# A change to a kernel

A Trainium2 kernel in raw Bass for eight cores. Each change is traced through the code before it is run; then its result is given, and at the end why.

## The inputs

From the reference program:

~~~python
D_MODEL = 1024
BATCH = 16
SEQ = 256
DEPTH = 2
DEC_BATCH = 4
DEC_SEQ = 1024
PAST_LEN = 512
GRID_W = 64
HEAD_DIM = 64
N_Q_HEADS = D_MODEL // 128
N_KV_HEADS = 2
GROUP = N_Q_HEADS // N_KV_HEADS
WINDOW = 128
ATTN_BLOCK = 128
ROPE_THETA = 10000.0
ROPE_AXIS_DIM = HEAD_DIM // 2
LRU_WIDTH = D_MODEL // 2
LRU_BLOCKS = 8
LRU_BLOCK_DIM = LRU_WIDTH // LRU_BLOCKS
LRU_CONV = 4
LRU_C = 8.0
CONF_WIDTH = D_MODEL // 2
CONF_CONV = 31
N_BRANCH = 3
BRANCH_WIDTH = D_MODEL // 2
Q_WIDTH = N_Q_HEADS * HEAD_DIM
KV_WIDTH = N_KV_HEADS * HEAD_DIM
IN_WIDTH = Q_WIDTH + 2 * KV_WIDTH + LRU_WIDTH + 2 * CONF_WIDTH
IN_SPLITS = (Q_WIDTH, Q_WIDTH + KV_WIDTH, Q_WIDTH + 2 * KV_WIDTH, Q_WIDTH + 2 * KV_WIDTH + LRU_WIDTH)
D_FF = 2816
FFN_CONV = 3
N_MOD = 6
ALPHA = (2 * DEPTH) ** 0.25
BETA = (8 * DEPTH) ** -0.25
LN_EPS = 1e-5
NEG_INF = -1e30
def setup_inputs(seed: int = 0) -> dict:
    key = jax.random.key(seed)
    ks = iter(jax.random.split(key, 48))
    f32 = jnp.float32
    def nrm(shape, scale):
        return jax.random.normal(next(ks), shape, f32) * scale
    u = jax.random.uniform(next(ks), (DEPTH, 2, LRU_WIDTH), f32, 0.9, 0.999)
    a_base = u ** (1.0 / LRU_C)
    lru_lambda = jnp.log(a_base) - jnp.log1p(-a_base)
    D = D_MODEL
    return {
        'x_prompt': nrm((BATCH, SEQ, D), 1.0),
        'x_sample': nrm((DEC_BATCH, DEC_SEQ, D), 1.0),
        'cache_k': nrm((DEC_BATCH, DEPTH, PAST_LEN, N_KV_HEADS, HEAD_DIM), 1.0),
        'cache_v': nrm((DEC_BATCH, DEPTH, PAST_LEN, N_KV_HEADS, HEAD_DIM), 1.0),
        'state_lru': nrm((DEC_BATCH, DEPTH, 2, LRU_WIDTH), 0.5),
        'c': nrm((DEC_BATCH, D), 1.0),
        'c_ctx': nrm((D,), 1.0),
        'w_mod': nrm((DEPTH, D, N_MOD * D), 0.5 * D ** -0.5),
        'b_mod': nrm((DEPTH, N_MOD * D), 0.01),
        'w_in': nrm((DEPTH, D, IN_WIDTH), D ** -0.5),
        'attn_sink': nrm((DEPTH, N_Q_HEADS), 1.0),
        'lru_conv_w': nrm((DEPTH, LRU_CONV, LRU_WIDTH), LRU_CONV ** -0.5),
        'lru_conv_b': nrm((DEPTH, LRU_WIDTH), 0.02),
        'lru_wa': nrm((DEPTH, 2, LRU_BLOCKS, LRU_BLOCK_DIM, LRU_BLOCK_DIM), LRU_BLOCK_DIM ** -0.5),
        'lru_ba': nrm((DEPTH, 2, LRU_WIDTH), 0.02),
        'lru_wx': nrm((DEPTH, 2, LRU_BLOCKS, LRU_BLOCK_DIM, LRU_BLOCK_DIM), LRU_BLOCK_DIM ** -0.5),
        'lru_bx': nrm((DEPTH, 2, LRU_WIDTH), 0.02),
        'lru_lambda': lru_lambda,
        'conf_dw_w': nrm((DEPTH, CONF_CONV, CONF_WIDTH), CONF_CONV ** -0.5),
        'conf_dw_b': nrm((DEPTH, CONF_WIDTH), 0.02),
        'conf_ln_g': 1.0 + nrm((DEPTH, CONF_WIDTH), 0.02),
        'conf_ln_b': nrm((DEPTH, CONF_WIDTH), 0.02),
        'w_branch': nrm((DEPTH, N_BRANCH, BRANCH_WIDTH, D), BRANCH_WIDTH ** -0.5),
        'w_merge': nrm((DEPTH, D, N_BRANCH * D), D ** -0.5),
        'b_merge': nrm((DEPTH, N_BRANCH * D), 0.02),
        'w_out': nrm((DEPTH, D, D), BETA * D ** -0.5),
        'ln1_g': 1.0 + nrm((DEPTH, D), 0.02),
        'ln1_b': nrm((DEPTH, D), 0.02),
        'ffn_w_up': nrm((DEPTH, D, 2 * D_FF), D ** -0.5),
        'ffn_conv_w': nrm((DEPTH, FFN_CONV, 2 * D_FF), FFN_CONV ** -0.5),
        'ffn_conv_b': nrm((DEPTH, 2 * D_FF), 0.02),
        'ffn_w_down': nrm((DEPTH, D_FF, D), BETA * D_FF ** -0.5),
        'ln2_g': 1.0 + nrm((DEPTH, D), 0.02),
        'ln2_b': nrm((DEPTH, D), 0.02),
    }
~~~

## The kernel

This version passes the check below. Parts that the changes do not touch are left out, as marked.

~~~python
from contextlib import ExitStack
import numpy as np
import concourse.bass as bass
import concourse.mybir as mybir
from concourse.bass_utils import run_bass_kernel_spmd
F32 = mybir.dt.float32
BF16 = mybir.dt.bfloat16
AF = mybir.ActivationFunctionType
ALU = mybir.AluOpType
D = 1024
T = 1024
DEPTH = 2
NSEG = 4
SEG = 256
# ... lines 15 to 19 left out
NEGM = -30000.0
NSLOT = 4
# ... lines 22 to 27 left out
for _n, _w in [("bmod", 48), ("lcw", 16), ("lcb", 4), ("lba", 8), ("lbx", 8), ("llam", 8), ("cw", 124),
               ("cb", 4), ("clg", 4), ("clb", 4), ("bm", 24), ("l1g", 8), ("l1b", 8), ("fcw", 132),
               ("fcb", 44), ("l2g", 8), ("l2b", 8), ("sink", 8)]:
# ... lines 31 to 40 stand in the diff
        jl = max(4 * th, kb - 1)
        jh = min(4 * th + 3, kb + 1)
# ... lines 43 to 49 stand in the diff
        _m += 128 * (_jh - _jl + 1)
MASK_COLS = _m
class Sig:
# ... lines 53 to 60 left out
class Ins:
    def __init__(self, ins):
        self.ins = ins
    def then_inc(self, sig, event):
        sig.mark(event)
        if self.ins is not None:
            self.ins.then_inc(sig.sem, sig.step)
class Lane:
# ... lines 69 to 71 left out
    def wait_ge(self, sig, event):
        if self.e is None:
            return
        v = sig.value[event]
        if self.seen.get(sig, 0) < v:
            self.e.wait_ge(sig.sem, v)
            self.seen[sig] = v
    def matmul(self, out, lhsT, rhs, start, stop):
        return Ins(self.e and self.e.matmul(out, lhsT, rhs, start=start, stop=stop))
    def transpose(self, out, in_, identity):
        return Ins(self.e and self.e.transpose(out=out, in_=in_, identity=identity))
    def activation(self, out, in_, func, **kw):
        return Ins(self.e and self.e.activation(out=out, in_=in_, func=func, **kw))
    def tensor_tensor(self, out, in0, in1, op):
        return Ins(self.e and self.e.tensor_tensor(out=out, in0=in0, in1=in1, op=op))
    def tensor_scalar(self, out, in0, scalar1, op0, scalar2=0.0, op1=ALU.add):
        return Ins(self.e and self.e.tensor_scalar(out=out, in0=in0, scalar1=scalar1, scalar2=scalar2, op0=op0, op1=op1))
    def scalar_tensor_tensor(self, out, in0, scalar, in1, op0, op1):
        return Ins(self.e and self.e.scalar_tensor_tensor(out=out, in0=in0, scalar=scalar, in1=in1, op0=op0, op1=op1))
    def tensor_tensor_scan(self, out, data0, data1, initial, op0, op1):
# ... lines 92 to 97 stand in the diff
        return Ins(self.e and self.e.memset(ap, value))
    def dma_start(self, out, in_):
        return Ins(self.e and self.e.dma_start(out=out, in_=in_))
class Banks:
    def __init__(self):
        self.of = {}
        self.again()
    def again(self):
        self.held = {}
# ... lines 107 to 112 stand in the diff
        before = self.held.get(b)
        self.held[b] = group
        self.of[group] = b
        return before
def build_program():
# ... lines 118 to 120 left out
        return nc.dram_tensor(name, list(shape), dt, kind="ExternalInput").ap()
    def dout(name, shape, dt=F32):
        return nc.dram_tensor(name, list(shape), dt, kind="ExternalOutput").ap()
    def sb(name, shape, dt):
        return es.enter_context(nc.sbuf_tensor("sb_" + name, list(shape), dt))
# ... lines 126 to 152 left out
    identb = sb("identb", [128, 128], BF16)
# ... lines 154 to 157 left out
    flag = sb("flag", [128, 1], F32)
    ctxb = sb("ctxb", [128, 1], F32)
# ... lines 160 to 163 left out
    ropec = sb("ropec", [128, T], BF16)
    ropes = sb("ropes", [128, T], BF16)
    maskb = sb("maskb", [128, MASK_COLS], BF16)
    lruw = sb("lruw", [128, 16, 128], BF16)
    lrudg = sb("lrudg", [128, 16, 128], BF16)
    esink = sb("esink", [128, 8], F32)
# ... lines 170 to 173 left out
    attnT = sb("attnT", [128, 4, T], BF16)
    lruT = sb("lruT", [128, 4, T], BF16)
    confT = sb("confT", [128, 4, T], BF16)
    xbpad2 = sb("xbpad", [128, 4 * NSEG * XBP], BF16)
    xbpad = xbpad2[:, :].rearrange("p (c s t) -> p c s t", c=4, s=NSEG)
# ... lines 179 to 183 left out
    psum = es.enter_context(nc.psum_tensor("ps", [128, 8, 512], F32))
# ... lines 185 to 192 left out
    def af32(off, shape):
        n = int(np.prod(shape[1:]))
        return shaped(arena[0:shape[0], off // 4:off // 4 + n], shape[1:])
    def abf(off, shape):
        n = int(np.prod(shape[1:]))
        return shaped(arena_b[0:shape[0], off // 2:off // 2 + n], shape[1:])
    def halves(ap):
        return ap.rearrange("p (s t) -> p s t", s=2)
    def segs(ap):
        return ap.rearrange("p (s t) -> p s t", s=NSEG)
    def tsl(th):
        return slice(th * 512, (th + 1) * 512)
    def V(l, name, col=0, n=1):
        o = _VOFF[name] + col
# ... lines 207 to 227 stand in the diff
    Ab = af32(10240, [128, T])
    Sb = af32(14336, [128, T])
    Ib = af32(18432, [128, T])
# ... lines 231 to 262 left out
    wpos = {}
# ... lines 264 to 266 left out
        wpos[name] = len(wtiles)
# ... lines 268 to 272 left out
    def wt_win(l, j):
        c0, nc_ = WIN_TILES[j]
        wt_add(("win", l, j), [((8, nc_), slice(0, 8), slice(0, nc_), rows(win_d[l, :, c0:c0 + nc_]))])
    for l in range(DEPTH):
# ... lines 277 to 287 stand in the diff
                wt_mod(l + 1, j)
        for n in range(8):
            wt_add(("mg", l, n), [((24, 128), slice(b * 8, b * 8 + 8), slice(0, 128),
# ... lines 291 to 300 left out
    w_end = {}
# ... lines 302 to 305 left out
    def sig(name, step=1):
        sigs.append(Sig(es.enter_context(nc.semaphore(name)), step))
        return sigs[-1]
    ld = {n: sig("ld_" + n, 16) for n in ("ident", "vecs", "cond", "flag", "h0", "ropec", "ropes", "mask", "lruw")}
# ... lines 310 to 314 left out
    st_k = sig("st_k", 16)
    st_v = sig("st_v", 16)
    st_h = sig("st_h", 16)
    st_y = [sig("st_y%d" % i, 16) for i in range(8)]
    grp = sig("grp")
    pv_done = sig("pv_done")
    ln_sum = sig("ln_sum")
    by_act = sig("by_act")
    by_dve = sig("by_dve")
# ... lines 324 to 326 left out
    mod_ok = sig("mod_ok")
    h_ok = sig("h_ok")
    lam_act = sig("lam_act")
    lam_dve = sig("lam_dve")
# ... lines 331 to 340 stand in the diff
    lru_dve = sig("lru_dve")
    fin_ok = sig("fin_ok")
# ... lines 343 to 356 left out
    banks = Banks()
    MODB = 7
    def PB(b):
        return psum[:, b, :]
    def PG(group):
        return psum[:, banks.of[group], :]
    def PG2(group):
        b = banks.of[group]
        return psum[:, b:b + 2, :]
    def PGS(group):
        return PG2(group).rearrange("p b (s t) -> p (b s) t", s=2)
# ... lines 368 to 380 stand in the diff
    def pe_bank(pe, group, b):
        before = banks.take(group, b)
        if before in by_act.value:
            pe.wait_ge(by_act, before)
        if before in by_dve.value:
            pe.wait_ge(by_dve, before)
        return PB(b)
    def pe_pair_at(pe, group, b0):
        for b in (b0, b0 + 1):
            before = banks.held.get(b)
            if before in by_act.value:
                pe.wait_ge(by_act, before)
            if before in by_dve.value:
                pe.wait_ge(by_dve, before)
            banks.held[b] = group
        banks.of[group] = b0
        return psum[:, b0:b0 + 2, :]
    def pe_weights(pe, name):
# ... lines 399 to 427 stand in the diff
            ins.then_inc(grp, ("win", l, cname, th))
# ... lines 429 to 506 stand in the diff
                    ins = pe.matmul(ps, lrudg[:, k * 4 + c, :], xbpad[:, c, 2 * th:2 * th + 2, k:k + SEG],
                                    start=(k == 0), stop=(k == 3))
                ins.then_inc(grp, ("lc", l, c, th))
            for d in range(2):
                for gt in range(2):
                    for th in range(2):
                        pe.wait_ge(ld["lruw"], l)
# ... lines 514 to 529 left out
        ps = pe_bank(pe, ("fin", l), banks.turn())
# ... lines 531 to 534 left out
        ps = [pe_bank(pe, ("ln", l, tag, q), banks.turn()) for q in range(4)]
# ... lines 536 to 542 left out
    def pe_merge(pe, l):
        for n in range(8):
            wg = pe_weights(pe, ("mg", l, n))
            for th in range(2):
                for b in range(3):
                    ps = pe_bank(pe, ("G", l, n, th, b), banks.turn())
                    for kc in range(8):
                        ins = pe.matmul(ps, wg[:, b * 8 + kc, :], hT[:, kc, tsl(th)], start=(kc == 0), stop=(kc == 7))
                    ins.then_inc(grp, ("G", l, n, th, b))
# ... lines 552 to 558 stand in the diff
                        pe.wait_ge(conf_ok, (l, 3))
                    ps = pe_bank(pe, ("P", l, n, th, b), banks.turn())
# ... lines 561 to 565 left out
    def pe_sums(pe, l, tag, th, n):
        idx = th * 8 + n
# ... lines 568 to 576 left out
        for idx in range(16 + LN_LAG):
# ... lines 578 to 591 left out
        group = ("up", l, i, hv)
        if th == 0:
            pe_pair_at(pe, group, 4 * (i % 2) + 2 * hv)
        ps = PG2(group)
        co = hv * 256 + (i % 2) * 128
        for kc in range(8):
# ... lines 598 to 603 left out
        for th in range(2):
# ... lines 605 to 611 left out
        banks.i = 0
# ... lines 613 to 618 left out
        group = ("dn", l, n, th)
        if k0 == 0:
            pe_bank(pe, group, (th * 8 + n) % 4)
        for kc in range(k0, k1):
# ... lines 623 to 638 left out
        for idx in range(16 + LN_LAG):
# ... lines 640 to 681 left out
        for th in range(2):
# ... lines 683 to 691 left out
        idx = th * 8 + n
# ... lines 693 to 698 left out
        ps = PG(("ln", l, tag, th, 0))
# ... lines 700 to 707 left out
    def act_h(act, l, tag, th, c):
# ... lines 709 to 715 left out
        act.activation(hT[:, c, tsl(th)], z, AF.Identity, bias=gb[:, part, 1, c:c + 1],
                       scale=gb[:, part, 0, c:c + 1]).then_inc(h_ok, (l if part else l + 1, part, c, th))
    def act_x(act, l, tag, c):
        act.wait_ge(h_ok, (l, 1, c, 1) if tag == "1" else (l + 1, 0, c, 1))
        g, b_ = ("l1g", "l1b") if tag == "1" else ("l2g", "l2b")
        act.activation(xT[:, c, :], xT[:, c, :], AF.Identity, bias=V(l, b_, c, 1), scale=V(l, g, c, 1)).then_inc(xn_ok, (l, tag, c))
# ... lines 722 to 744 left out
    def act_prelude(act, l):
        act.activation(der[:, 40:48], V(l, "llam", 0, 8), AF.Exp, scale=-1.0).then_inc(lam_act, (l, "exp"))
        act.wait_ge(lam_dve, (l, "plus"))
        act.activation(der[:, 32:40], der[:, 40:48], AF.Ln).then_inc(lam_act, (l, "log"))
        act.activation(esink[:], V(l, "sink", 0, 8), AF.Exp).then_inc(sink_ok, l)
        if l == 0:
            act.wait_ge(mod_ok, (0, "A"))
            for th in range(2):
                act.wait_ge(by_dve, ("xt", 4 * th + 3, 1))
                act.wait_ge(by_act, ("xt", 4 * th + 3, 0))
# ... lines 755 to 798 stand in the diff
            for th in range(2):
                group = ("win", l, "g%d" % c, th)
# ... lines 801 to 803 left out
                act.activation(Sb[:, tsl(th)], PG(group), AF.Sigmoid).then_inc(by_act, group)
            for th in range(2):
                act.wait_ge(grp, ("lc", l, c, th))
                act.activation(xl[:, tsl(th)], PG(("lc", l, c, th)), AF.Identity,
                               bias=V(l, "lcb", c, 1)).then_inc(by_act, ("lc", l, c, th))
            for d in range(2):
# ... lines 810 to 813 left out
                for th in range(2):
                    for gt, dst, o in ((0, Rb, 48), (1, Ib, 56)):
                        group = ("gt", l, c, d, gt, th)
                        act.wait_ge(grp, group)
                        act.activation(dst[:, tsl(th)], PG(group), AF.Tanh, bias=der[:, o + d * 4 + c:o + 1 + d * 4 + c],
                                       scale=0.5).then_inc(by_act, group)
# ... lines 820 to 830 left out
    def act_conf(act, l):
        act.wait_ge(lru_ok, (l, 3))
        act_ln(act, l, "c", 4, lambda c: cvo[:, c, :], lambda c: (by_dve, ("cc", l, c, 1)), LN_EPS)
        for c in range(4):
            act.wait_ge(ln_dve, (l, "c", "norm", c))
            act.activation(confT[:, c, :], cvo[:, c, :], AF.Silu, bias=V(l, "clb", c, 1),
                           scale=V(l, "clg", c, 1)).then_inc(conf_ok, (l, c))
    def act_merge(act, l):
        for n in range(8):
            for th in range(2):
                it = n * 2 + th
                for b in range(3):
# ... lines 843 to 845 left out
                    act.activation(sgb[:, it % 2, b, :], PG(("G", l, n, th, b)), AF.Sigmoid,
                                   bias=V(l, "bm", b * 8 + n, 1)).then_inc(by_act, ("G", l, n, th, b))
# ... lines 848 to 889 left out
        dve.tensor_scalar(der[:, 0:8], modT[:, l, 8:16], 1.0, ALU.add).then_inc(mod_ok, (l, "A"))
# ... lines 891 to 896 left out
    def dve_mod_b(dve, l):
# ... lines 898 to 902 left out
        dve.tensor_scalar(der[:, 16:24], modT[:, l, 32:40], 1.0, ALU.add).then_inc(mod_ok, (l, "sc2"))
        dve.wait_ge(mod_ok, (l, "sc2"))
        dve.tensor_tensor(gb[:, 1, 0, :], der[:, 16:24], V(l, "l1g", 0, 8), ALU.mult)
        dve.tensor_tensor(gb[:, 1, 1, :], der[:, 16:24], V(l, "l1b", 0, 8), ALU.mult).then_inc(mod_ok, (l, "bs2"))
        dve.wait_ge(mod_ok, (l, "bs2"))
        dve.tensor_tensor(gb[:, 1, 1, :], gb[:, 1, 1, :], modT[:, l, 24:32], ALU.add).then_inc(mod_ok, (l, "B"))
    def dve_prelude(dve, l):
        dve.wait_ge(lam_act, (l, "exp"))
        dve.tensor_scalar(der[:, 40:48], der[:, 40:48], 1.0, ALU.add).then_inc(lam_dve, (l, "plus"))
# ... lines 912 to 975 stand in the diff
                dve.wait_ge(by_act, ("win", l, "g%d" % c, th))
                dve.tensor_tensor(upad[:, c, 2 * th:2 * th + 2, 15:15 + SEG], halves(PG(group)), halves(Sb[:, tsl(th)]),
                                  ALU.mult).then_inc(by_dve, group)
            dve.wait_ge(by_dve, ("win", l, "a%d" % c, 1))
            dve.tensor_scalar(upad[:, c, 1:4, 0:15], upad[:, c, 0:3, SEG:SEG + 15], flag[:, 0:1], ALU.mult)
            dve.tensor_scalar(upad[:, c, 0:3, SEG + 15:SEG + 30], upad[:, c, 1:4, 15:30], flag[:, 0:1],
                              ALU.mult).then_inc(uh_ok, (l, c))
# ... lines 983 to 985 left out
            for d in range(2):
# ... lines 987 to 998 left out
                for i, s in enumerate(range(NSEG) if d == 0 else range(NSEG - 1, -1, -1)):
                    lo, hi = s * SEG, (s + 1) * SEG
# ... lines 1001 to 1031 left out
        for th in range(2):
# ... lines 1033 to 1072 left out
        r_ = rstd2[:, th, :]
# ... lines 1074 to 1137 left out
        dve.tensor_scalar(ctxb[:], flag[:], -1.0, ALU.add, -NEGM, ALU.mult).then_inc(consts, "ctxb")
# ... lines 1139 to 1158 left out
    def pool_weights(pool, upto):
        while pool.tile <= min(upto, len(wtiles) - 1):
            i = pool.tile
            if i >= NSLOT:
                pool.wait_ge(grp, w_end.get(i - NSLOT))
            for shape, ks, ns, src in wtiles[i]:
                pool.dma_start(slot_view(i % NSLOT, *shape)[:, ks, ns], src).then_inc(w_in[i % NSLOT], i)
            pool.tile = i + 1
    def pool_use(pool, name, ahead=NSLOT - 1):
# ... lines 1168 to 1174 stand in the diff
            ins = pool.tensor_scalar(cdg[:, c % 2, k, :], identb[:], V(l, "cw", k * 4 + c, 1), ALU.mult)
        ins.then_inc(cdg_ok, (l, c))
    def pool_program(pool):
        pool.tile = 0
        pool_weights(pool, NSLOT - 1)
        pool.dma_start(ropec[:], ropec_d).then_inc(ld["ropec"], 0)
        pool.dma_start(ropes[:], ropes_d).then_inc(ld["ropes"], 0)
        pool.dma_start(maskb[:], maskb_d).then_inc(ld["mask"], 0)
# ... lines 1183 to 1185 left out
        pool.wait_ge(ld["vecs"], 0)
        for l in range(DEPTH):
            if l > 0:
                pool.wait_ge(grp, ("fin", l - 1))
# ... lines 1190 to 1204 stand in the diff
            pool.memset(upad[:, :, 3, SEG + 15:SEG + 30], 0.0).then_inc(pads, (l, "u", 1))
            for i in range(16):
                ins = pool.tensor_scalar(lrudg[:, i, :], identb[:], V(l, "lcw", i, 1), ALU.mult)
            ins.then_inc(lrudg_ok, l)
            for g in range(2):
# ... lines 1210 to 1225 stand in the diff
            for j in range(2):
                pool_use(pool, ("out", l, j))
            for c in range(NFF):
# ... lines 1229 to 1238 left out
    def sp_program(sp):
        sp.dma_start(ident[:], ident_d).then_inc(ld["ident"], 0)
        sp.dma_start(vecs[:], vecs_d.rearrange("l p n -> p l n")).then_inc(ld["vecs"], 0)
        sp.dma_start(condt[:], cond_d).then_inc(ld["cond"], 0)
        sp.dma_start(flag[:], flag_d).then_inc(ld["flag"], 0)
        sp.dma_start(h0t[:], h0_d).then_inc(ld["h0"], 0)
        for tb in range(8):
            sp.dma_start(XIN[tb], x_d[tb * 128:(tb + 1) * 128, :]).then_inc(xin_in[tb], 0)
        for l in range(DEPTH):
            sp.wait_ge(h_ok, (l, 0, 7, 1))
# ... lines 1249 to 1257 stand in the diff
        for tb in range(8):
            sp.wait_ge(by_act, ("yt", tb, 0))
            sp.wait_ge(by_dve, ("yt", tb, 1))
            sp.dma_start(y_d[tb * 128:(tb + 1) * 128, :], YT[tb]).then_inc(st_y[tb], 0)
        for l in range(DEPTH):
            sp.wait_ge(st_k, l)
            sp.wait_ge(st_v, l)
            sp.wait_ge(st_h, l)
# ... lines 1266 to 1293 left out
def _rope_tables(active):
    c = np.ones((128, T), np.float32)
    s = np.zeros((128, T), np.float32)
    if active:
# ... lines 1298 to 1301 left out
        for p in range(128):
# ... lines 1303 to 1308 left out
            c[p] = np.cos(ang)
            s[p] = -np.sin(ang) if jj < 16 else np.sin(ang)
# ... lines 1311 to 1318 stand in the diff
            off = MASK_OFF[(th, kb)]
            for j in range(jl, jh + 1):
                q = np.arange(128)[None, :]
                if sample:
                    ok = np.abs((kb * 128 + k) - (j * 128 + q)) <= 128
                else:
# ... lines 1325 to 1336 stand in the diff
    cols = []
# ... lines 1338 to 1357 stand in the diff
            c = int(name[2])
            cols.append(768 + c * 128 + np.arange(128))
# ... lines 1360 to 1365 left out
    cols = np.concatenate(cols)
# ... lines 1367 to 1404 left out
        sh[k] = np.ascontiguousarray(np.asarray(inp[k], np.float32))
    return sh
def make_in_maps(inp):
    sh = _prep_shared(inp)
    xs = np.asarray(inp["x_sample"], np.float32)
    xp = np.asarray(inp["x_prompt"], np.float32)
    ck = np.asarray(inp["cache_k"], np.float32)
# ... lines 1412 to 1420 left out
    for core in range(8):
# ... lines 1422 to 1459 left out
    for core in range(8):
# ... lines 1461 to 1472 left out
~~~

## The check

Each version is built for the chip and then run in the instruction-level simulator with its race detector on. The run must end, and the outputs must be finite and agree with the reference within bounds. A version can fail by a data race, a semaphore race, a deadlock, NaN or inf, wrong values, a read of memory that it has not written, or a refusal by the build. The simulator fills memory that was never written with NaN and refuses most reads of bytes that still belong to an earlier tile.

## Change 1, to the kernel above

~~~diff
--- before.py
+++ after.py
@@ -31,10 +31,11 @@
     _VOFF[_n] = _o
     _o += _w
 NV = _o
-WIN_CHUNKS = ["q0", "qp0", "q1", "qp1", "q2", "qp2", "q3", "qp3", "kA", "kAp", "kB", "kBp",
-              "v", "xb0", "xb1", "xb2", "xb3", "a0", "g0", "a1", "g1", "a2", "g2", "a3", "g3"]
+WIN_CHUNKS = ["kA", "v", "q0", "q1", "q2", "q3", "xb0", "xb1", "xb2", "xb3",
+              "a0", "g0", "a1", "g1", "a2", "g2", "a3", "g3"]
 NWIN = len(WIN_CHUNKS) * 128
-WIN_TILES = [(0, 512), (512, 512), (1024, 512), (1536, 128), (1664, 512), (2176, 512), (2688, 512)]
+WIN_TILES = [(0, 512), (512, 256), (768, 512), (1280, 512), (1792, 512)]
+SWAP16 = list(range(16, 32)) + list(range(16))
 def band_tiles(th):
     out = []
     for kb in range(max(0, 4 * th - 1), min(8, 4 * th + 5)):
@@ -43,7 +44,7 @@
         out.append((kb, jl, jh))
     return out
 MASK_OFF = {}
-_m = 512
+_m = 0
 for _th in range(2):
     for (_kb, _jl, _jh) in band_tiles(_th):
         MASK_OFF[(_th, _kb)] = _m
@@ -92,6 +93,8 @@
         return Ins(self.e and self.e.tensor_tensor_scan(out=out, data0=data0, data1=data1, initial=initial, op0=op0, op1=op1))
     def tensor_copy(self, out, in_):
         return Ins(self.e and self.e.tensor_copy(out=out, in_=in_))
+    def stream_shuffle(self, out, in_, mask):
+        return Ins(self.e and self.e.stream_shuffle(out=out, in_=in_, mask=mask))
     def reciprocal(self, out, in_):
         return Ins(self.e and self.e.reciprocal(out=out, in_=in_))
     def memset(self, ap, value):
@@ -107,6 +110,10 @@
         self.i = 0
     def turn(self):
         b = self.i % 7
+        self.i += 1
+        return b
+    def turn8(self):
+        b = self.i % 8
         self.i += 1
         return b
     def take(self, group, b):
@@ -207,21 +214,22 @@
         return vecs[:, l, o:o + n]
     XIN = [af32(i * 4096, [128, 1024]) for i in range(8)]
     qT = abf(0, [128, 4, T])
-    kz = abf(8192, [128, 4, T])
-    ktok = af32(16384, [128, 8, 128])
-    vtok = af32(20480, [128, 8, 128])
-    vaug = abf(24576, [128, 4, 8, 128])
-    ckf = af32(32768, [128, 4, 128])
-    cksf = af32(34816, [128, 4, 128])
-    ckz = abf(36864, [128, 4, 512])
-    cvaug = abf(40960, [128, 4, 4, 128])
-    NPT = 4
-    vraw = af32(45056, [128, T])
-    pt = abf(45056, [128, NPT, 512])
-    kraw = af32(49152, [128, T])
-    rd = af32(49152, [128, 2, 512])
-    rt1 = af32(53248, [128, 2, 512])
-    rt2 = af32(57344, [128, 2, 512])
+    kT = abf(8192, [128, 2, T])
+    ckT = abf(12288, [128, 2, 512])
+    NPT = 6
+    pt = [abf(16384 + i * 2048, [128, 2, 512]) for i in range(NPT)]
+    kraw = af32(16384, [128, T])
+    vraw = af32(20480, [128, T])
+    vaug = abf(28672, [128, 4, 8, 128])
+    cvaug = abf(36864, [128, 4, 4, 128])
+    ktok = af32(40960, [128, 8, 128])
+    vtok = af32(45056, [128, 8, 128])
+    ckf = af32(49152, [128, 4, 128])
+    cksf = af32(51200, [128, 4, 128])
+    rsh = (af32(14336, [128, 512]), af32(55296, [128, 512]))
+    rt1 = (af32(53248, [128, 512]), af32(57344, [128, 512]))
+    rd = af32(57344, [128, 512])
+    ob = af32(59392, [128, 512])
     xl = af32(0, [128, T])
     xlb = abf(4096, [128, T])
     Rb = af32(6144, [128, T])
@@ -277,11 +285,11 @@
         if l == 0:
             for j in range(4):
                 wt_mod(0, j)
-        for j in range(4):
+        for j in range(3):
             wt_win(l, j)
         for j in range(4, 12):
             wt_mod(l, j)
-        for j in range(4, 7):
+        for j in range(3, 5):
             wt_win(l, j)
         if l + 1 < DEPTH:
             for j in range(4):
@@ -331,10 +339,13 @@
     sink_ok = sig("sink_ok")
     lrudg_ok = sig("lrudg_ok")
     pads = sig("pads")
-    zeros = sig("zeros")
+    ones_ok = sig("ones_ok")
+    vaug_ok = sig("vaug_ok")
+    rope_ok = sig("rope_ok")
     rot_ok = sig("rot_ok")
     rd_ok = sig("rd_ok")
     xbh_ok = sig("xbh_ok")
+    attn_ok = sig("attn_ok")
     uh_ok = sig("uh_ok")
     xlb_ok = sig("xlb_ok")
     lru_act = sig("lru_act")
@@ -368,13 +379,13 @@
     def two(ap):
         return ap.rearrange("p (b t) -> p b t", b=2)
     att_tiles = []
-    for h in range(8):
+    for c in range(4):
         for th in range(2):
             tl = [("ctx", kc, 0, 0) for kc in range(4)] + [("band",) + bt for bt in band_tiles(th)]
             for ti, t_ in enumerate(tl):
-                att_tiles.append((h, th, ti, len(tl), t_))
+                att_tiles.append((c, th, ti, len(tl), t_))
     NT = len(att_tiles)
-    LAG = 3
+    LAG = 5
     LN_LAG = 3
     Z_AT = {"1": (0, 0, 0, 2, 1, 2, 1, 2), "2": (0, 0, 0, 2, 3, 3, 0, 0)}
     YT_AT = {14: (0, 1), 15: (2, 3)}
@@ -399,29 +410,29 @@
         i = wpos[name]
         pe.wait_ge(w_in[i % NSLOT], i)
         return wview(name)
-    def pe_mod(pe, l, j):
+    def pe_mod(pe, l, j, n4s=range(4)):
         wv = pe_weights(pe, ("mod", l, j))
         pe.wait_ge(scond_ok, 0)
-        if j == 0 and l > 0:
-            pe.wait_ge(mod_ok, (l - 1, "B"))
-            pe_bank(pe, ("mod", l, j), MODB)
-        elif j == 4:
-            pe.wait_ge(mod_ok, (l, "A"))
+        if n4s[0] == 0 and j == 0:
+            pe_bank(pe, ("mod", l, "A"), MODB)
+        elif n4s[0] == 0 and j == 4:
+            pe_bank(pe, ("mod", l, "B"), MODB)
         ps = PB(MODB)
-        for n4 in range(4):
+        for n4 in n4s:
             col = j * 4 + n4
             for kc in range(8):
                 ins = pe.matmul(ps[:, col:col + 1], wv[:, kc, n4 * 128:(n4 + 1) * 128], scond[:, kc:kc + 1],
                                 start=(kc == 0), stop=(kc == 7))
-        ins.then_inc(grp, ("mod", l, j))
-        w_end[wpos[("mod", l, j)]] = ("mod", l, j)
-    def pe_win(pe, l, cname, ths=(0, 1)):
+        if n4s[-1] == 3:
+            ins.then_inc(grp, ("mod", l, j))
+            w_end[wpos[("mod", l, j)]] = ("mod", l, j)
+    def pe_win(pe, l, cname, ths=(0, 1), turn=banks.turn):
         col = WIN_CHUNKS.index(cname) * 128
         j = [i for i, (c0, n_) in enumerate(WIN_TILES) if c0 <= col < c0 + n_][0]
         off = col - WIN_TILES[j][0]
         wv = pe_weights(pe, ("win", l, j))
         for th in ths:
-            ps = pe_bank(pe, ("win", l, cname, th), banks.turn())
+            ps = pe_bank(pe, ("win", l, cname, th), turn())
             for kc in range(8):
                 pe.wait_ge(h_ok, (l, 0, kc, th))
                 ins = pe.matmul(ps, wv[:, kc, off:off + 128], hT[:, kc, tsl(th)], start=(kc == 0), stop=(kc == 7))
@@ -429,78 +440,78 @@
         w_end[wpos[("win", l, j)]] = ("win", l, cname, 1)
     def pe_attn_in(pe, l):
         for th in range(2):
-            for cname in WIN_CHUNKS[:13]:
-                pe_win(pe, l, cname, (th,))
+            for cname in WIN_CHUNKS[:10]:
+                pe_win(pe, l, cname, (th,), banks.turn8)
         for name, raw in (("k", kraw), ("v", vraw)):
             for th in range(2):
                 pe.wait_ge(by_act, ("win", l, "kA" if name == "k" else "v", th))
-                ps = pe_bank(pe, ("tok", l, name, th), banks.turn())
+                ps = pe_bank(pe, ("tok", l, name, th), banks.turn8())
                 for q in range(4):
                     blk = th * 4 + q
                     ins = pe.transpose(ps[:, q * 128:(q + 1) * 128], raw[:, blk * 128:(blk + 1) * 128], ident[:])
                 ins.then_inc(grp, ("tok", l, name, th))
         for vi, (sig_, src) in enumerate(((ck_in, ckf), (cks_in, cksf))):
             pe.wait_ge(sig_, l)
-            ps = pe_bank(pe, ("ck", l, vi), banks.turn())
+            ps = pe_bank(pe, ("ck", l, vi), banks.turn8())
             for kc in range(4):
                 ins = pe.transpose(ps[:, kc * 128:(kc + 1) * 128], src[:, kc, :], ident[:])
             ins.then_inc(grp, ("ck", l, vi))
     def pe_scores(pe, l, gi):
-        h, th, ti, ntl, (kind, kb, jl, jh) = att_tiles[gi]
-        c, g, e_ = h // 2, h // 4, h % 2
+        c, th, ti, ntl, (kind, kb, jl, jh) = att_tiles[gi]
+        g = c // 2
         pe.wait_ge(rot_ok, (l, "q%d" % c, th))
-        ps = pe_bank(pe, ("S", l, gi), gi % 4)
+        ps = pe_pair_at(pe, ("S", l, gi), 2 * (gi % 2))
+        ver = [0 if e_ == g else 1 for e_ in range(2)]
+        own = [slice(64 * e_, 64 * e_ + 64) for e_ in range(2)]
         if kind == "ctx":
-            pe.wait_ge(zeros, (l, 1, 1))
             pe.wait_ge(by_act, ("ck", l, 1))
-            ins = pe.matmul(ps, ckz[:, g * 2 + e_, kb * 128:(kb + 1) * 128], qT[:, c, tsl(th)], start=True, stop=True)
+            for e_ in range(2):
+                ins = pe.matmul(ps[:, e_, :], ckT[own[e_], ver[e_], kb * 128:(kb + 1) * 128], qT[own[e_], c, tsl(th)],
+                                start=True, stop=True)
         else:
-            pe.wait_ge(zeros, (l, 0, 1))
-            pe.wait_ge(rot_ok, (l, "kB", 1))
+            pe.wait_ge(rot_ok, (l, "kA", 1))
+            pe.wait_ge(ld["mask"], 0)
             n = (jh - jl + 1) * 128
             mo = MASK_OFF[(th, kb)]
-            pe.wait_ge(ld["mask"], 0)
-            pe.matmul(ps[:, 0:n], kz[:, g * 2 + e_, kb * 128:(kb + 1) * 128], qT[:, c, jl * 128:(jh + 1) * 128],
-                      start=True, stop=False)
-            ins = pe.matmul(ps[:, 0:n], identb[:], maskb[:, mo:mo + n], start=False, stop=True)
+            for e_ in range(2):
+                pe.matmul(ps[:, e_, 0:n], kT[own[e_], ver[e_], kb * 128:(kb + 1) * 128], qT[own[e_], c, jl * 128:(jh + 1) * 128],
+                          start=True, stop=False)
+            for e_ in range(2):
+                ins = pe.matmul(ps[:, e_, 0:n], identb[:], maskb[:, mo:mo + n], start=False, stop=True)
         ins.then_inc(grp, ("S", l, gi))
     def pe_values(pe, l, gi):
-        h, th, ti, ntl, (kind, kb, jl, jh) = att_tiles[gi]
-        e_, g = h % 2, h // 4
-        if ti == 0:
-            pe_bank(pe, ("O", l, h, th), 4 + (h * 2 + th) % 2)
-        ps = PG(("O", l, h, th))
+        c, th, ti, ntl, (kind, kb, jl, jh) = att_tiles[gi]
+        g = c // 2
         if kind == "ctx":
-            pe.wait_ge(zeros, (l, 3, 1))
+            pe.wait_ge(ones_ok, (l, "ctx", 1))
             pe.wait_ge(cv_in, l)
-            vv, q0, q1 = cvaug[:, g * 2 + e_, kb, :], 0, 512
+            q0, q1 = 0, 512
         else:
-            pe.wait_ge(zeros, (l, 2, 1))
-            pe.wait_ge(by_dve, ("tok", l, "v", 1))
-            pe.wait_ge(by_act, ("tok", l, "v", 1))
-            vv, q0, q1 = vaug[:, g * 2 + e_, kb, :], jl * 128 - th * 512, (jh + 1) * 128 - th * 512
+            pe.wait_ge(vaug_ok, (l, 1))
+            q0, q1 = jl * 128 - th * 512, (jh + 1) * 128 - th * 512
         pe.wait_ge(by_act, ("S", l, gi))
-        ins = pe.matmul(ps[:, q0:q1], vv, pt[:, gi % NPT, 0:q1 - q0], start=(ti == 0), stop=(ti == ntl - 1))
-        ins.then_inc(pv_done, (l, gi))
+        for e_ in range(2):
+            group = ("O", l, c, th, e_)
+            if ti == 0:
+                pe_bank(pe, group, 4 + (2 * (c * 2 + th) + e_) % 3)
+            vv = cvaug[:, g * 2 + e_, kb, :] if kind == "ctx" else vaug[:, g * 2 + e_, kb, :]
+            ins = pe.matmul(PG(group)[:, q0:q1], vv, pt[gi % NPT][:, e_, 0:q1 - q0], start=(ti == 0), stop=(ti == ntl - 1))
+            ins.then_inc(pv_done, (l, gi, e_))
     def pe_attn(pe, l):
-        modj = 4
         for gi in range(NT + LAG):
             if gi < NT:
                 pe_scores(pe, l, gi)
-                h, th, ti = att_tiles[gi][:3]
-                if ti == 0 and th == 1 and modj < 12:
-                    pe_mod(pe, l, modj)
-                    modj += 1
+                c, th, ti = att_tiles[gi][:3]
+                if ti % 2 == 1:
+                    pe_mod(pe, l, 4 + 2 * c + th, (ti // 2,))
             if gi >= LAG:
                 pe_values(pe, l, gi - LAG)
     def pe_lru(pe, l):
         for c in range(4):
-            pe_win(pe, l, "xb%d" % c)
-        for c in range(4):
             pe_win(pe, l, "a%d" % c)
             pe_win(pe, l, "g%d" % c)
             for th in range(2):
-                pe.wait_ge(xbh_ok, (l, c))
+                pe.wait_ge(xbh_ok, l)
                 pe.wait_ge(pads, (l, "xb", 1)); pe.wait_ge(lrudg_ok, l)
                 ps = pe_bank(pe, ("lc", l, c, th), banks.turn())
                 for k in range(4):
@@ -552,7 +563,7 @@
                 wb = pe_weights(pe, ("br", l, n))
                 for b, src in ((0, attnT), (1, lruT), (2, confT)):
                     if b == 0:
-                        pe.wait_ge(by_dve, ("O", l, 7, 1))
+                        pe.wait_ge(attn_ok, (l, 3, 1))
                     elif b == 1:
                         pe.wait_ge(lru_ok, (l, 3))
                     else:
@@ -755,44 +766,43 @@
                 for c in range(8):
                     act.activation(hT[:, c, tsl(th)], xT[:, c, tsl(th)], AF.Identity, bias=modT[:, 0, c:c + 1],
                                    scale=der[:, c:c + 1]).then_inc(h_ok, (0, 0, c, th))
-        else:
-            for c in range(8):
-                act_x(act, l - 1, "2", c)
+    def act_attn_in(act, l, th):
+        act.wait_ge(grp, ("win", l, "kA", th))
+        act.activation(kraw[:, tsl(th)], PG(("win", l, "kA", th)), AF.Copy).then_inc(by_act, ("win", l, "kA", th))
+        act.wait_ge(grp, ("win", l, "v", th))
+        act.activation(vraw[:, tsl(th)], PG(("win", l, "v", th)), AF.Copy).then_inc(by_act, ("win", l, "v", th))
+        for c in range(4):
+            group = ("win", l, "xb%d" % c, th)
+            act.wait_ge(grp, group)
+            act.activation(xbpad[:, c, 2 * th:2 * th + 2, 2:2 + SEG], halves(PG(group)), AF.Copy).then_inc(by_act, group)
     def act_attn(act, l):
         for th in range(2):
-            act.wait_ge(grp, ("win", l, "kA", th))
-            act.wait_ge(by_dve, ("win", l, "kA", th))
-            act.activation(kraw[:, tsl(th)], PG(("win", l, "kA", th)), AF.Copy).then_inc(by_act, ("win", l, "kA", th))
-            act.wait_ge(grp, ("win", l, "v", th))
-            act.activation(vraw[:, tsl(th)], PG(("win", l, "v", th)), AF.Copy).then_inc(by_act, ("win", l, "v", th))
-        for th in range(2):
-            act.wait_ge(by_dve, ("tok", l, "v", th))
-            for g in range(2):
-                src = PG(("tok", l, "v", th)).rearrange("p (q t) -> p q t", q=4)[:, :, g * 64:(g + 1) * 64]
-                act.activation(vaug[:, g * 2, th * 4:(th + 1) * 4, 0:64], src, AF.Copy).then_inc(by_act, ("tok", l, "v", th))
-        for vi, (lo, hi) in enumerate(((0, 3), (2, 1))):
+            act_attn_in(act, l, th)
+        for name, tok in (("k", ktok), ("v", vtok)):
+            for th in range(2):
+                group = ("tok", l, name, th)
+                act.wait_ge(grp, group)
+                act.activation(tok[:, th * 4:(th + 1) * 4, :], PG(group).rearrange("p (q t) -> p q t", q=4),
+                               AF.Copy).then_inc(by_act, group)
+        for vi in range(2):
             act.wait_ge(grp, ("ck", l, vi))
-            ps = PG(("ck", l, vi))
-            act.activation(ckz[0:64, lo, :], ps[0:64, :], AF.Copy).then_inc(by_act, ("ck", l, vi))
-            act.activation(ckz[64:128, hi, :], ps[64:128, :], AF.Copy).then_inc(by_act, ("ck", l, vi))
+            act.activation(ckT[:, vi, :], PG(("ck", l, vi)), AF.Copy).then_inc(by_act, ("ck", l, vi))
         for gi in range(NT):
             kind, kb, jl, jh = att_tiles[gi][4]
             act.wait_ge(grp, ("S", l, gi))
             if gi >= NPT:
-                act.wait_ge(pv_done, (l, gi - NPT))
-            ps = PG(("S", l, gi))
+                act.wait_ge(pv_done, (l, gi - NPT, 1))
+            ps = PG2(("S", l, gi))
             if kind == "ctx":
                 act.wait_ge(consts, "ctxb")
-                act.activation(pt[:, gi % NPT, :], ps, AF.Exp, scale=0.125, bias=ctxb[:, 0:1]).then_inc(by_act, ("S", l, gi))
+                act.activation(pt[gi % NPT], ps, AF.Exp, scale=0.125, bias=ctxb[:, 0:1]).then_inc(by_act, ("S", l, gi))
             else:
                 n = (jh - jl + 1) * 128
-                act.activation(pt[:, gi % NPT, 0:n], ps[:, 0:n], AF.Exp, scale=0.125).then_inc(by_act, ("S", l, gi))
+                act.activation(pt[gi % NPT][:, :, 0:n], ps[:, :, 0:n], AF.Exp, scale=0.125).then_inc(by_act, ("S", l, gi))
     def act_lru(act, l):
-        for c in range(4):
-            for th in range(2):
-                group = ("win", l, "xb%d" % c, th)
-                act.wait_ge(grp, group)
-                act.activation(xbpad[:, c, 2 * th:2 * th + 2, 2:2 + SEG], halves(PG(group)), AF.Copy).then_inc(by_act, group)
+        if l > 0:
+            for c in range(8):
+                act_x(act, l - 1, "2", c)
         act.wait_ge(st_k, l)
         act.wait_ge(st_v, l)
         for c in range(4):
@@ -912,64 +922,56 @@
         dve.wait_ge(lam_act, (l, "log"))
         dve.tensor_scalar(der[:, 32:40], der[:, 32:40], -4.0, ALU.mult).then_inc(lam_dve, (l, "lam"))
         dve.tensor_scalar(der[:, 48:64], V(l, "lba", 0, 16), 0.5, ALU.mult).then_inc(lam_dve, (l, "half"))
-    def dve_rope(dve, l, base, th, before):
-        g0, g1 = ("win", l, base, th), ("win", l, base[0] + "p" + base[1] if base[0] == "q" else base + "p", th)
-        t1, t2 = rt1[:, th, :], rt2[:, th, :]
-        if before is not None:
-            dve.wait_ge(rot_ok, (l, before, th))
-        dve.wait_ge(grp, g0)
-        dve.tensor_tensor(t1, PG(g0), ropec[:, tsl(th)], ALU.mult).then_inc(by_dve, g0)
-        dve.wait_ge(grp, g1)
-        dve.tensor_tensor(t2, PG(g1), ropes[:, tsl(th)], ALU.mult).then_inc(by_dve, g1)
-        dve.wait_ge(by_dve, g1)
-        if base[0] == "q":
-            dve.tensor_tensor(qT[:, int(base[1]), tsl(th)], t1, t2, ALU.add).then_inc(rot_ok, (l, base, th))
+    def dve_rope(dve, l, name, th):
+        group = ("win", l, name, th)
+        t1, sh = rt1[th], rsh[th]
+        dve.wait_ge(grp, group)
+        dve.stream_shuffle(sh, PG(group), SWAP16).then_inc(rope_ok, (l, name, th, "shuffle"))
+        dve.tensor_tensor(t1, PG(group), ropec[:, tsl(th)], ALU.mult).then_inc(by_dve, group)
+        dve.wait_ge(rope_ok, (l, name, th, "shuffle"))
+        dve.tensor_tensor(sh, sh, ropes[:, tsl(th)], ALU.mult).then_inc(rope_ok, (l, name, th, "sin"))
+        dve.wait_ge(by_dve, group)
+        dve.wait_ge(rope_ok, (l, name, th, "sin"))
+        if name == "kA":
+            dve.tensor_tensor(kT[0:64, 1, tsl(th)], t1[64:128, :], sh[64:128, :], ALU.add)
+            dve.tensor_tensor(kT[64:128, 1, tsl(th)], t1[0:64, :], sh[0:64, :], ALU.add)
+            dve.tensor_tensor(kT[:, 0, tsl(th)], t1, sh, ALU.add).then_inc(rot_ok, (l, name, th))
         else:
-            lo, hi = (0, 3) if base == "kA" else (2, 1)
-            dve.tensor_tensor(kz[0:64, lo, tsl(th)], t1[0:64, :], t2[0:64, :], ALU.add)
-            dve.tensor_tensor(kz[64:128, hi, tsl(th)], t1[64:128, :], t2[64:128, :], ALU.add).then_inc(rot_ok, (l, base, th))
+            dve.tensor_tensor(qT[:, int(name[1]), tsl(th)], t1, sh, ALU.add).then_inc(rot_ok, (l, name, th))
+        dve.wait_ge(rot_ok, (l, name, th))
     def dve_attn(dve, l):
         dve.wait_ge(ld["ropec"], 0)
         dve.wait_ge(ld["ropes"], 0)
         for th in range(2):
-            before = None
-            for base in ("q0", "q1", "q2", "q3", "kA", "kB"):
-                dve_rope(dve, l, base, th, before)
-                before = base
-        for name, tok in (("k", ktok), ("v", vtok)):
-            for th in range(2):
-                group = ("tok", l, name, th)
-                dve.wait_ge(grp, group)
-                src = PG(group).rearrange("p (q t) -> p q t", q=4)
-                dve.tensor_copy(tok[:, th * 4:(th + 1) * 4, :], src).then_inc(by_dve, group)
-                if name == "v":
-                    for g in range(2):
-                        dve.tensor_copy(vaug[:, g * 2 + 1, th * 4:(th + 1) * 4, 64:128],
-                                        src[:, :, g * 64:(g + 1) * 64]).then_inc(by_dve, group)
+            for name in ("kA", "q0", "q1", "q2", "q3"):
+                dve_rope(dve, l, name, th)
+        dve.wait_ge(ld["flag"], 0)
+        dve.wait_ge(by_act, ("win", l, "xb3", 1))
+        dve.tensor_scalar(xbpad[:, :, 1:4, 0:2], xbpad[:, :, 0:3, SEG:SEG + 2], flag[:, 0:1], ALU.mult)
+        dve.tensor_scalar(xbpad[:, :, 0:3, SEG + 2:SEG + 3], xbpad[:, :, 1:4, 2:3], flag[:, 0:1], ALU.mult).then_inc(xbh_ok, l)
         gi = -1
-        for h in range(8):
+        for c in range(4):
             for th in range(2):
                 gi += 4 + len(band_tiles(th))
-                c, e_, par = h // 2, h % 2, (h * 2 + th) % 2
-                own = slice(e_ * 64, e_ * 64 + 64)
-                oth = slice(64 - e_ * 64, 128 - e_ * 64)
-                r_ = rd[own, par, :]
-                ps = PG(("O", l, h, th))
-                dve.wait_ge(pv_done, (l, gi))
                 dve.wait_ge(sink_ok, l)
-                dve.tensor_scalar(r_, ps[oth, :], esink[own, h:h + 1], ALU.add).then_inc(rd_ok, (l, h, th, 0))
-                dve.wait_ge(rd_ok, (l, h, th, 0))
-                dve.reciprocal(r_, r_).then_inc(rd_ok, (l, h, th, 1))
-                dve.wait_ge(rd_ok, (l, h, th, 1))
-                dve.tensor_tensor(attnT[own, c, tsl(th)], ps[own, :], r_, ALU.mult).then_inc(by_dve, ("O", l, h, th))
+                if (c, th) != (0, 0):
+                    dve.wait_ge(attn_ok, (l, c if th else c - 1, 1 - th))
+                for e_ in range(2):
+                    group = ("O", l, c, th, e_)
+                    own = slice(e_ * 64, e_ * 64 + 64)
+                    oth = slice(64 - e_ * 64, 128 - e_ * 64)
+                    ps = PG(group)
+                    dve.wait_ge(pv_done, (l, gi, e_))
+                    dve.tensor_scalar(rd[own, :], ps[oth, :], esink[own, 2 * c + e_:2 * c + e_ + 1], ALU.add).then_inc(rd_ok, (l, c, th, e_))
+                    dve.tensor_copy(ob[own, :], ps[own, :]).then_inc(by_dve, group)
+                dve.wait_ge(rd_ok, (l, c, th, 1))
+                dve.reciprocal(rd, rd).then_inc(rd_ok, (l, c, th, 2))
+                dve.wait_ge(rd_ok, (l, c, th, 2))
+                dve.wait_ge(by_dve, ("O", l, c, th, 1))
+                dve.tensor_tensor(attnT[:, c, tsl(th)], ob, rd, ALU.mult).then_inc(attn_ok, (l, c, th))
     def dve_lru(dve, l):
         dve.wait_ge(ld["flag"], 0)
         dve.wait_ge(ld["h0"], 0)
-        for c in range(4):
-            dve.wait_ge(by_act, ("win", l, "xb%d" % c, 1))
-            dve.tensor_scalar(xbpad[:, c, 1:4, 0:2], xbpad[:, c, 0:3, SEG:SEG + 2], flag[:, 0:1], ALU.mult)
-            dve.tensor_scalar(xbpad[:, c, 0:3, SEG + 2:SEG + 3], xbpad[:, c, 1:4, 2:3], flag[:, 0:1],
-                              ALU.mult).then_inc(xbh_ok, (l, c))
         for c in range(4):
             for th in range(2):
                 group = ("win", l, "a%d" % c, th)
@@ -1168,7 +1170,7 @@
         pool_weights(pool, wpos[name] + ahead)
     def pool_cdg(pool, l, c):
         if c < 2:
-            pool.wait_ge(pv_done, (l, NT - 1))
+            pool.wait_ge(pv_done, (l, NT - 1, 1))
         else:
             pool.wait_ge(grp, ("cc", l, c - 2, 1))
         for k in range(31):
@@ -1190,15 +1192,9 @@
             pool.dma_start(lruw[:], lruw_d[l]).then_inc(ld["lruw"], l)
             pool.wait_ge(h_ok, (l, 0, 7, 1))
             for e_ in range(2):
-                pool.memset(kz[64 * e_:64 * e_ + 64, 1 - e_::2, :], 0.0).then_inc(zeros, (l, 0, e_))
-                pool.wait_ge(zeros, (l, 0, e_))
+                pool.memset(cvaug[:, e_::2, :, 64 - 64 * e_:128 - 64 * e_], 1.0).then_inc(ones_ok, (l, "ctx", e_))
             for e_ in range(2):
-                pool.memset(ckz[64 * e_:64 * e_ + 64, 1 - e_::2, :], 0.0).then_inc(zeros, (l, 1, e_))
-                pool.wait_ge(zeros, (l, 1, e_))
-            for e_ in range(2):
-                pool.memset(cvaug[:, e_::2, :, 64 - 64 * e_:128 - 64 * e_], 1.0).then_inc(zeros, (l, 3, e_))
-            for e_ in range(2):
-                pool.memset(vaug[:, e_::2, :, 64 - 64 * e_:128 - 64 * e_], 1.0).then_inc(zeros, (l, 2, e_))
+                pool.memset(vaug[:, e_::2, :, 64 - 64 * e_:128 - 64 * e_], 1.0).then_inc(ones_ok, (l, "band", e_))
             pool.memset(xbpad[:, :, 0, 0:2], 0.0).then_inc(pads, (l, "xb", 0))
             pool.memset(xbpad[:, :, 3, SEG + 2:SEG + 3], 0.0).then_inc(pads, (l, "xb", 1))
             pool.memset(upad[:, :, 0, 0:15], 0.0).then_inc(pads, (l, "u", 0))
@@ -1210,16 +1206,23 @@
                 for e_ in range(2):
                     pool.dma_start(cvaug[:, g * 2 + e_, :, e_ * 64:(e_ + 1) * 64],
                                    cv_d[l][:, g * 64:(g + 1) * 64].rearrange("(k p) n -> p k n", p=128)).then_inc(cv_in, l)
-            for j in range(4):
+            for j in range(3):
                 pool_use(pool, ("win", l, j))
-            for j in range(4, 12):
+            pool_use(pool, ("mod", l, 4))
+            for th in range(2):
+                pool.wait_ge(by_act, ("tok", l, "v", th))
+                for g in range(2):
+                    for e_ in range(2):
+                        ins = pool.tensor_copy(vaug[:, g * 2 + e_, th * 4:(th + 1) * 4, e_ * 64:(e_ + 1) * 64],
+                                               vtok[:, th * 4:(th + 1) * 4, g * 64:(g + 1) * 64])
+                ins.then_inc(vaug_ok, (l, th))
+            for j in range(5, 12):
                 pool_use(pool, ("mod", l, j))
             pool_cdg(pool, l, 0)
             pool_cdg(pool, l, 1)
-            for j in range(4, 7):
+            for j in range(3, 5):
                 pool_use(pool, ("win", l, j))
-                if j >= 5:
-                    pool_cdg(pool, l, j - 3)
+                pool_cdg(pool, l, j - 1)
             for n in range(8):
                 pool_use(pool, ("mg", l, n))
                 pool_use(pool, ("br", l, n), NSLOT - 2)
@@ -1249,9 +1252,9 @@
             sp.dma_start(ckf, ck_d[l].rearrange("(k p) n -> p k n", p=128)).then_inc(ck_in, l)
             sp.dma_start(cksf[:, :, 0:64], ck_d[l][:, 64:128].rearrange("(k p) n -> p k n", p=128)).then_inc(cks_in, l)
             sp.dma_start(cksf[:, :, 64:128], ck_d[l][:, 0:64].rearrange("(k p) n -> p k n", p=128)).then_inc(cks_in, l)
-            sp.wait_ge(by_dve, ("tok", l, "k", 1))
+            sp.wait_ge(by_act, ("tok", l, "k", 1))
             sp.dma_start(nk_d[l].rearrange("(b p) n -> p b n", p=128), ktok).then_inc(st_k, l)
-            sp.wait_ge(by_dve, ("tok", l, "v", 1))
+            sp.wait_ge(by_act, ("tok", l, "v", 1))
             sp.dma_start(nv_d[l].rearrange("(b p) n -> p b n", p=128), vtok).then_inc(st_v, l)
             sp.wait_ge(by_act, ("fin", l))
             sp.dma_start(nh_d[l], fint[:, :]).then_inc(st_h, l)
@@ -1311,8 +1314,6 @@
     return c, s
 def _mask_table(sample):
     m = np.zeros((128, MASK_COLS), np.float32)
-    if not sample:
-        m[:, 0:512] = NEGM
     k = np.arange(128)[:, None]
     for th in range(2):
         for (kb, jl, jh) in band_tiles(th):
@@ -1325,12 +1326,6 @@
                     ok = np.broadcast_to(np.array(kb // 2 == j // 2), (128, 128))
                 m[:, off + (j - jl) * 128: off + (j - jl + 1) * 128] = np.where(ok, 0.0, NEGM)
     return m
-def _partner(cols64):
-    cols64 = np.asarray(cols64)
-    idx = np.arange(64)
-    j = idx % 32
-    p = np.where(j < 16, idx + 16, idx - 16)
-    return cols64[p]
 def _prep_shared(inp):
     sh = {}
     w_in = np.asarray(inp["w_in"], np.float32)
@@ -1338,20 +1333,11 @@
     qc = lambda h: np.arange(h * 64, (h + 1) * 64)
     kc = lambda g: 512 + np.arange(g * 64, (g + 1) * 64)
     for name in WIN_CHUNKS:
-        if name.startswith("qp"):
-            c = int(name[2])
-            cols.append(np.concatenate([_partner(qc(2 * c)), _partner(qc(2 * c + 1))]))
-        elif name.startswith("q"):
+        if name.startswith("q"):
             c = int(name[1])
             cols.append(np.concatenate([qc(2 * c), qc(2 * c + 1)]))
         elif name == "kA":
             cols.append(np.concatenate([kc(0), kc(1)]))
-        elif name == "kB":
-            cols.append(np.concatenate([kc(1), kc(0)]))
-        elif name == "kAp":
-            cols.append(np.concatenate([_partner(kc(0)), _partner(kc(1))]))
-        elif name == "kBp":
-            cols.append(np.concatenate([_partner(kc(1)), _partner(kc(0))]))
         elif name == "v":
             cols.append(640 + np.arange(128))
         elif name.startswith("xb"):
~~~

### Trace

1. Hunks in order.
 - `WIN_CHUNKS`, `WIN_TILES`: 18 chunks in 5 tiles; partner and kB chunks leave; `SWAP16` is new. `MASK_OFF` starts at 0.
 - `stream_shuffle` and `turn8` (banks 0 to 7) are added.
 - Arena: kT, ckT, six `pt` pairs, kraw, vraw, vaug, cvaug, ktok, vtok, rsh, rt1, rd and ob get new offsets.
 - Weight order: 3 win tiles, mod 4 to 11, then 2 win tiles.
 - Signals `ones_ok`, `vaug_ok`, `rope_ok` and `attn_ok` replace `zeros`. `att_tiles` go per head pair; `LAG = 5`.
 - PE: `pe_mod` by quarter, scores in bank pairs, O in banks 4 to 6, xb moved early.
 - ACT: copies kA, v, xb, tok and ck; `act_x` moves to `act_lru`.
 - DVE: rope by shuffle, one xb halo, paired normalisation. Pool: vaug copies. SP: waits on `by_act`. Host: columns and mask.

2. Host and tiles. 18*128 = 2304, and the last tile is (1792, 512), ending at 2304. Tile 0 holds kA, v, q0, q1; tile 1 q2, q3; tile 2 xb0 to xb3; tiles 3 and 4 the a/g pairs. No chunk straddles a tile. `SWAP16` sends j to j+16 or j-16 inside 32 partitions, which equals the old `_partner`, and `ropes` still carries the sign. Closed.

3. Arena bytes: qT 0-8192, kT to 12288, ckT to 14336, rsh[0] to 16384, pt 16384-28672 (6*2048), vaug to 36864, cvaug to 40960, ktok to 45056, vtok to 49152, ckf to 51200, cksf to 53248, rt1[0] to 55296, rsh[1] to 57344, rt1[1]/rd to 59392, ob to 61440. The old top was also 61440. Intended overlaps are pt over kraw/vraw and rd over rt1[1]. ACT waits `grp, ("tok", l, name, th)` for all four transposes before its first exp, so kraw and vraw have been read. rd follows `dve.wait_ge(rot_ok, (l, name, th))`. The lines that place cdg and the later LRU buffers are left out, so their overlap with the new ktok/vtok cannot be settled.

4. Weight slots. Let win0 be at w. `pool_use(("mod", l, 4))` loads up to w+6, whose wait is on w+2, the end of xb3; PE reaches that without vaug. Pool then waits `by_act, ("tok", l, "v", th)`, produced without Pool. Loading w+7 needs mod 4, finished at gi = 7, while band values start at PE step 9; the vaug copies precede that Pool wait. `pool_cdg` 2 and 3 run with two further tiles already loaded, as before. No cycle.

5. Mod quarters. Each `band_tiles` gives 5 tiles, so each (c, th) has 9; NT = 72. Odd ti = 1, 3, 5, 7 give n4 = 0, 1, 2, 3, and j = 4+2c+th runs 4 to 11. Bank 7 is now also used by `turn8`. Can a win matmul overwrite mod A before its read? Each win matmul waits `h_ok`, which for l = 0 follows `act.wait_ge(mod_ok, (0, "A"))`; that orders it. Before mod B, `pe_bank` waits for the holder, a win, tok or ck group marked in `by_act` or `by_dve`. The explicit wait on `mod_ok (l-1, "B")` is gone; the call site of `dve_mod_b` is left out, so this order rests on unseen lines.

6. Scores. gi = 0 takes banks 0,1; gi = 1 banks 2,3; gi = 2 banks 0,1 after `by_act ("S", l, 0)`. For c = 0, g = 0: e_ = 0 uses version 0 (kv0 at partitions 0-63), and e_ = 1 uses version 1 (kv0 at 64-127), written by `kT[64:128, 1, ...]` from `t1[0:64]`. For c = 2, g = 1: e_ = 0 uses version 1, kv1 at 0-63. Both correct; the swapped cksf matches. The two K=64 matmuls lie on different row tiles but in different banks.

7. Values. ACT at gi waits `pv_done (gi-6, 1)`; PE at step gi computes values gi-5. Exp of gi-2 needs values gi-8, issued at step gi-3, so there is no deadlock. O banks go 4,5 / 6,4 / 5,6; the last pair (index 14, 15) takes 6, 4. Reuse waits on `by_dve` of the old group, placed on the ob copy after the sum read. DVE ends at gi = 8, 17, ..., 71, the right last tiles. The `attn_ok` wait guards rd and ob: (0,1) waits (0,0), (1,0) waits (0,1).

8. vaug. Pool memsets one half and copies the other from vtok after ACT wrote it; PE waits `vaug_ok (l, 1)`. cvaug ones: `ones_ok (l, "ctx", 1)`. Each is SBUF to SBUF, legal on Pool.

9. xb. ACT's copies follow `grp`; DVE waits `by_act (..., "xb3", 1)`, the last of eight. The halo writes columns 0:2 and SEG+2 and reads SEG:SEG+2 and 2:3; disjoint. PE waits `xbh_ok, l`. With xbh early, xl (0-4096) can be written before DVE's last normalisation, but of SBUF that reads ob, rd and esink only; qT was already consumed by PE.

10. Rope on DVE. The shuffle reads PSUM into SBUF; the next multiply reads the same PSUM; `by_dve` sits on the second. The in-place sin multiply waits for the shuffle, the add for both. The tensor_tensor inputs t1 and sh start in the same quadrant. The q banks have one reader, DVE; v, xb, tok and ck have one reader, ACT. kA is different.

11. Is the kA bank read by two engines at once? ACT: `act.wait_ge(grp, ("win", l, "kA", th))`, then `act.activation(kraw[:, tsl(th)], PG(("win", l, "kA", th)), AF.Copy)`. DVE: `dve.wait_ge(grp, group)`, then `stream_shuffle(sh, PG(group), SWAP16)` and the ropec multiply of `PG(group)`. Both wait on the same PE increment. The removed line `act.wait_ge(by_dve, ("win", l, "kA", th))` was the only order between them, and no new wait on either side replaces it. kA is the first chunk of each th: on DVE it is the first rope and on ACT the first copy, so both streams can start together on one bank over all 128 partitions.

12. What such a pair means. The PSUM page of the Trainium skill says ScalarE-read with VectorE-read on one bank and quadrant raises a collision, reads against reads included, and that colliding readers mostly get wrong data. Bank reuse is still safe, since `pe_bank` waits on both marks for kA; only the two readers are unordered. Whether the detector counts two reads is not shown, which leaves doubt. The check names a bank conflict as a race.

13. Weighing. Layout, rope arithmetic, bank turns, slots and signal order close where printed. Buffers behind left-out lines (cdg, mod B) remain open. The one visible defect is the unordered ACT and DVE access to kA's bank, met at the first win group of layer 0. The forecast is a data race of the bank-conflict kind; a pass stays quite possible if two reads are tolerated.

Verdict before the run: it fails with a data race (chance of passing: 45 in 100).

### Result

The version failed with a data race.

~~~text
PsumBankConflict: PSUM bank conflict (core 0): DVE READ(ps) and the earlier Activation READ(ps) both use PSUM bank 0, partitions 0-31, and nothing orders them: the earlier instruction is Activation instruction #30 and engine DVE is only synchronized with Activation instructions through #21.
Prior Instruction I-7748 : ACT Activation out=[dt.float32@sb_arena_set+4096:[[15360, 128], [1, 512]]] in=[dt.float32@ps_set:[[4096, 128], [1, 512]], 0, 1, 0] func=ActivationFunctionType.Copy  update:S[by_act]++1
Current Instruction I-9696 : DVE StreamShuffle out=[dt.float32@sb_arena_set+3584:[[15360, 128], [1, 512]]] in=[dt.float32@ps_set:[[4096, 128], [1, 512]]] mask=(16, 17, 18, 19, 20, 21, 22, 23, 24, 25, 26, 27, 28, 29, 30, 31, 0, 1, 2, 3, 4, 5, 6, 7, 8, 9, 10, 11, 12, 13, 14, 15)  update:S[rope_ok]++1
~~~

## Trying a fix

Step 11 found this fault. Activation #30 writes arena element 4096, `kraw` of th 0; the DVE shuffle writes 3584, `rsh[0]`. Both read PSUM bank 0, and DVE is synchronized with Activation only through #21. The dropped `by_dve` wait on kA must return before the ACT copy.

~~~diff
--- before.py
+++ after.py
@@ -769,4 +769,5 @@
     def act_attn_in(act, l, th):
         act.wait_ge(grp, ("win", l, "kA", th))
+        act.wait_ge(by_dve, ("win", l, "kA", th))
         act.activation(kraw[:, tsl(th)], PG(("win", l, "kA", th)), AF.Copy).then_inc(by_act, ("win", l, "kA", th))
         act.wait_ge(grp, ("win", l, "v", th))
~~~

`by_dve` for kA is raised by the ropec multiply, after the shuffle on the same engine, so ACT starts when both DVE reads are over. The printed rope path waits on no ACT event that needs this copy, so no cycle arises. The other new PSUM groups have one reader engine each. The risk is a fault the early stop hid, in the arena overlaps or the order of bank 7, which rest on left-out lines. Chance of passing: 72 in 100.

The patched version failed with a data race.

~~~text
RaceCondition: Single-core race (core 0)
WRITE(sb_arena) without proper synchronization with prior op READ(sb_arena) that updates st_k to 16, but this WRITE only waited on st_k >= 0. The prior op is SDMA packets on HWDGE queue of SP (qSPDynamicHW) engines 0,1,2,3,4,5,6,7,8,9,10,11,12,13,14,15 (#16 on engine 0).
Prior Instruction I-12855 :  SP DMACopy out=[dt.float32@nk_set:[[128, 128], [16384, 8], [1, 128]]] in=[dt.float32@sb_arena_set+10240:[[15360, 128], [128, 8], [1, 128]]] queue=qSPDynamicHW mode=Copy oob_is_err=True cce_op=AluOpType.bypass single_packet=False ant_dge_precooked=True  update:S[st_k]+=16
[cut]
~~~

### A second try, on top of the first

The bank conflict is gone; a fault it hid now shows. The prior read is layer 0's SP copy of `ktok` (arena element 10240, byte 40960) to `nk_d`, raising `st_k` to 16. The overwriting instruction is cut; it waited only for 0. The change moved `ktok` from 16384 to 40960. At 16384 it lay under `Sb` and `Ib`, which ACT writes after its `st_k` and `st_v` waits; at 40960 the likely writer is Pool's `cdg`, whose place is left out. `pool_cdg` waits only for `pv_done`, which says nothing of SP's copy. DVE's LRU work follows ACT's waits through the g groups. So Pool is to wait for `st_k`, and for `st_v` in case `cdg` also reaches `vtok` beside it. SP's copies follow ACT's tok marks, before any `cdg` write, so the waits close no cycle.

~~~diff
--- before.py
+++ after.py
@@ -1173,4 +1173,6 @@
         if c < 2:
             pool.wait_ge(pv_done, (l, NT - 1, 1))
+            pool.wait_ge(st_k, l)
+            pool.wait_ge(st_v, l)
         else:
             pool.wait_ge(grp, ("cc", l, c - 2, 1))
~~~

Both output copies are complete before Pool builds `cdg`, so neither `ktok` nor `vtok` is overwritten while SP's packets read it. The next layer's `st_k` and `st_v` increments come after ACT's waits on the counted ones, so the added waits bring no semaphore race. The cut name of the writer is the main risk; a further hidden overlap, or the order of `mod_ok` and bank 7 in layer 1, is the other. Chance of passing: 77 in 100.

The patched version passed the check.

The run confirms that both reported faults are gone and that the two `st` waits close no cycle; the patched version was not run on a chip. The patch cures both, giving up the overlap of ACT's kA copy with DVE's reads. "must return" is false: DVE waiting on `by_act` for kA would also do. That Pool's `cdg` was the writer is a guess at left-out lines, now likely. The `st_v` wait was not tested alone.

## Why change 1 failed

The rule that decides the first fault: a `grp` event orders each reader behind the matmul, not one reader behind the other. Before the change `act.wait_ge(by_dve, ("win", l, "kA", th))` held ACT back until DVE had read the bank.

By the Trainium skill, a ScalarE read together with a VectorE read on one bank and quadrant raises `PSUM_COLLISION`, and colliding readers mostly get wrong data. A run on a chip would be spoiled whenever the two overlap (not run).

The second fault has its own rule: an engine's write over the source of a DMA must be ordered behind that DMA's reads, for instance by a wait on its full count, its own or another engine's, and `pv_done` counts matmuls only.

The trace in hindsight. Step 11 decided it. The result settles step 12's doubt, since the detector counts two reads.

Step 10's "tensor_tensor inputs t1 and sh start in the same quadrant" holds: each add slices both at the same partition. The recounted 72 tiles, bank turns and arena bytes agree with the code. Step 12's "The check names a bank conflict as a race" is false: the printed check names a data race and a semaphore race but no bank conflict, and only the result files `PsumBankConflict` under a data race. Step 4's "two further tiles" undercounts, since `ahead=NSLOT - 1` loads three past the named tile; its conclusion stands.

Steps 3, 5 and 13 left cdg and mod B open on left-out lines. Step 3's doubt over ktok was borne out: the first try's run reported a write over its bytes that nothing ordered behind SP's copy, and the patched version passes with Pool waiting on `st_k` and `st_v` before cdg. The printed lines do not show cdg's offset, so that it lies over ktok is likely only. The lines that order mod B are not printed either, but the patched version leaves them unchanged and the check found no fault there.

To carry over. When a change drops a wait between two engines that read the same PSUM group, check that another wait still orders them: by the Trainium skill, two reads of one bank and quadrant collide as well. When it moves a buffer that a DMA reads, check that whatever next writes the new place is ordered behind that DMA's reads, for instance by a wait on its full count, its own or another engine's.
